# A change to a kernel

A Trainium2 kernel in raw Bass. Each change is traced through the code before it is run; then its result is given, and at the end why.

## The inputs

From the reference program:

~~~python
D_MODEL = 1024
BATCH = 1
SEQ = 512
DEPTH = 2
N_EVEN = (DEPTH + 1) // 2
N_ODD = DEPTH // 2
D_PLE = 256
D_FF = 4 * D_MODEL
DN_ALPHA = (2.0 * DEPTH) ** 0.25
DN_BETA = (8.0 * DEPTH) ** -0.25
LN_EPS = 1e-5
NEG = -1e30
A_HEADS = 4
A_DH = D_MODEL // 8
A_W = A_HEADS * A_DH
A_CONV = 4
A_CHUNK = 64
B_HEADS = 8
B_DH = 64
B_W = B_HEADS * B_DH
B_KV = 2
B_HPG = B_HEADS // B_KV
B_KVW = B_KV * B_DH
B_CMP_LEN = 32
B_CMP_STRIDE = 16
B_CMP_HID = 128
B_SEL_BLK = 64
B_SEL_N = 16
B_WIN = 512
B_QBLK = 64
C_HEADS = 8
C_DN = 128
C_DR = 64
C_DV = 128
C_QL = 512
C_KVL = 256
C_IDX_HEADS = 8
C_IDX_DH = 64
C_IDX_DR = 32
C_TOPK = 256
C_QBLK = 128
ROPE_BASE = 10000.0
EVEN_SIZES = (A_W, A_W, A_W, A_W, A_HEADS, A_HEADS, B_W, B_KVW, B_KVW, B_KVW, B_KVW, B_KVW, B_KVW, 3 * B_HEADS)
ODD_SIZES = (C_QL, C_KVL, C_DR, C_IDX_DH, C_IDX_HEADS)
D_MIX = D_MODEL
CHUNK = 128
A_GROUPS = 4
A_WIDTH = D_MIX // 4
A_HEAD = A_WIDTH // A_GROUPS
B_GROUPS = 4
B_WIDTH = D_MIX // 4
CONV_W = 3
def setup_inputs(seed=0):
    out = dict(first_inputs(seed))
    for name, value in second_inputs(seed + 1).items():
        if name != "x":
            out[name + "_2"] = value
    return out
def setup_inputs(seed=0):
    import zlib
    import numpy as np
    out = dict(_drawn_inputs(seed))
    spreads = {}
    factors = {'e_a_i_b': 8.0,
     'e_a_norm': 8.0,
     'e_b_cmp_pos': 8.0,
     'e_b_cmp_w1': 5.015,
     'e_b_cmp_w2': 2.897,
     'e_b_g_b': 8.0,
     'o_q_norm': 8.0,
     'o_kv_norm': 8.0,
     'o_ik_g': 8.0,
     'o_ik_b': 8.0}
    for name, (base, spread) in spreads.items():
        noise = np.random.default_rng([zlib.crc32(name.encode()), seed]).standard_normal(out[name].shape)
        drawn = base * np.exp(spread * noise) if base else spread * noise
        out[name] = __import__('jax').numpy.asarray(drawn.astype(out[name].dtype))
    for name, factor in factors.items():
        out[name] = (out[name] * factor).astype(out[name].dtype)
    return out
~~~

## The kernel

This version passes the check below. Parts that the changes do not touch are left out, as marked.

~~~python
from contextlib import ExitStack
import numpy as np
import concourse.bass as bass
from concourse import mybir
F = mybir.dt.float32
R = mybir.dt.float32r
B = mybir.dt.bfloat16
I32 = mybir.dt.int32
ACT = mybir.ActivationFunctionType
ALU = mybir.AluOpType
AX = mybir.AxisListType.X
T, D, DFF, DFF2 = 512, 1024, 4096, 2816
NT = T // 128
# ... lines 14 to 22 left out
P_CONV, P_QN, P_KVN, P_CV2, P_GN, P_BS, P_POS = 0, 32, 36, 38, 50, 58, 66
# ... lines 24 to 31 left out
    def at(self, *name):
        if self.known is None:
            return None
        sem, value = self.known[name]
        return sem, self.sems[sem], value
# ... lines 37 to 53 left out
    def wait_ge(self, event):
        if event is None:
            return
        name, sem, value = event
        if value > self.passed.get(name, 0):
            self.eng.wait_ge(sem, value)
            self.passed[name] = value
# ... lines 61 to 69 left out
        before, self.tenant[b], self.place[key] = self.tenant[b], key, b
# ... lines 71 to 97 left out
class Handover:
# ... lines 99 to 101 left out
    def next(self, kind):
        self.kind, self.round = kind, self.round + 1
    def updated(self, tt, c):
# ... lines 105 to 107 left out
        if self.kind == "none":
            self.pending.add(tt)
            return
        self.mean(tt)
        self.half.add(tt)
# ... lines 113 to 116 left out
    def finish(self, tt):
        if tt in self.half:
# ... lines 119 to 122 left out
            self.pending.add(tt)
    def turn(self, tt):
        self.finish(tt)
        if tt in self.pending and self.kind != "final":
            self.pending.remove(tt)
            self.turn_(tt)
            self.moved.add(tt)
# ... lines 130 to 152 left out
        self.n, self.view, self.halves, self.before, self.after = n, view, halves, before, after
        self.unit, self.name, self.items = None, None, []
class Item:
    def __init__(self, tag, load, halves, before, k0, kn, low, unit=None, p=None):
        self.tag, self.load, self.halves, self.before, self.k0, self.low, self.unit, self.p = tag, load, halves, before, k0, low, unit, p
        self.cols = kn - k0, load.view.shape[2]
class Plan:
    def __init__(self):
        self.loads, self.items, self.raw_at, self.split_at, self.pair, self.half = [], [], {}, {}, 0, 0
        self.wide, self.after, self.share = False, None, 0
    def pairs(self, n):
        out = []
        for _ in range(n):
# ... lines 166 to 171 left out
        before = [self.raw_at[x] for x in halves if x in self.raw_at]
# ... lines 173 to 181 left out
        before = sorted({self.split_at[x] for x in halves if x in self.split_at})
# ... lines 183 to 194 left out
    def units(self, tag, keys):
        units, loaded = [], set()
# ... lines 197 to 204 left out
        for i, p in product_order(len(units)):
            u = units[i]
            if i not in loaded:
                loaded.add(i)
# ... lines 209 to 246 left out
        plan.wide, plan.after = True, ("even", "odd")[i]
# ... lines 248 to 291 left out
def memory(nc, k):
    def sb(name, shape, dt=F):
        return nc.alloc_sbuf_tensor(name, shape, dt)
    k.con, k.par = sb("con", [128, C_N]), sb("par", [128, P_N])
# ... lines 296 to 299 left out
    k.xh, k.xl = sb("xh", [128, 8, T], R), sb("xl", [128, 8, T], R)
# ... lines 301 to 304 left out
    k.hi = [sb(f"whi{i}", [128, SLOT], R) for i in range(2)]
# ... lines 306 to 335 left out
    def wide():
        with ExitStack() as sc:
# ... lines 338 to 351 left out
            s.x = {p: [x[:, kk:kk + 4, t] for x in (k.xh, k.xl)] for p, kk, t in ((1, 0, early), (2, 4, early), (3, 0, late), (4, 4, late))}
            s.x.update({p: [x[:, p - 5, :, :] for x in (s.ah, s.al)] for p in (5, 6, 7)})
# ... lines 354 to 361 left out
    def odd():
        with ExitStack() as sc:
# ... lines 364 to 367 left out
            s.krT, s.kiT = tmp("krT", [128, T]), tmp("kiT", [128, T])
# ... lines 369 to 373 left out
            s.qi, s.o = s.qo[:, :, :].rearrange("p a (b c) -> p (a b) c", c=T), s.qo
# ... lines 375 to 384 left out
    def mixer(l):
        with ExitStack() as sc:
# ... lines 387 to 398 left out
            s.cv = k.par[:, P_CV2 + 6 * l:P_CV2 + 6 * l + 6].rearrange("p (j c) -> p j c", c=2)
# ... lines 400 to 436 left out
def tensor_program(nc, k):
    pe, M, at, made, ring, con = Engine(nc.tensor), nc.tensor, k.at, k.made, k.ring, k.con
    xh, xl, ident, idb, cmb = k.xh, k.xl, k.ident, k.idb, k.cmb
    x = (xh, xl)
    slots = Slots(k.plan.items, lambda j: None)
    def take(key, keep=False):
        before = ring.take(key, keep)
# ... lines 444 to 465 left out
    def turned(tt):
        pe.wait_ge(at("xl", ho.round, tt))
# ... lines 468 to 532 left out
    def tm_part(j, kr, bank, key, tt, src, nk, need, n, turns=True, last=False):
# ... lines 534 to 537 left out
        for kk in range(*kr):
            if need:
                pe.wait_ge(at(*need(kk, tt)))
            i = mm3(bank[:, 0:n], src[0][:, kk, s], src[1][:, kk, s], wh[:, kk - kr[0], :], wl[:, kk - kr[0], :],
                    kk == 0, kk == nk - 1)
        names = [("made", key)] if kr[1] == nk else []
# ... lines 544 to 547 left out
    def tm(tag, name, c0, c1, src, nk=8, need=None, early=False, turns=True, after=None, turn_after=1):
        for c in range(c0, c1, 512):
            n = min(512, c1 - c)
            key = [(*name, c, tt) for tt in range(NT)]
            if early and c + 512 >= c1:
                parts = k_items(nk)
                for tts in ((0, 1), (2, 3)):
                    for tt in tts:
                        take(key[tt], True)
                    for p, kr in enumerate(parts):
                        j = slots.get(tag, 0 if tts[0] else p)
                        for tt in tts:
                            tm_part(j, kr, ring.of(key[tt]), key[tt], tt, src, nk, need, n, last=tt == 3)
                            if kr[1] == nk:
# ... lines 562 to 573 left out
            for kr in k_items(nk):
                j = slots.get(tag)
                for tt in range(NT):
                    tm_part(j, kr, ring.of(key[tt]), key[tt], tt, src, nk, need, n, turns, tt == NT - 1)
                    if kr[1] == nk:
# ... lines 579 to 605 left out
    def run(units):
        for _ in units:
            pass
    def even():
# ... lines 610 to 616 left out
        for kk in range(8):
            i = mm3(bank[0:96, :], wh[:, kk, :], wl[:, kk, :], xh[:, kk, :], xl[:, kk, :], kk == 0, kk == 7)
        i.then_inc(*made.inc(("made", ("e_g",)), ("used", j)))
        slots.done()
        run(tm_units("e_vs", ("e_vs",), 256, x))
# ... lines 622 to 653 left out
        run(qk0)
# ... lines 655 to 662 left out
        run(qk1)
        made.so_far(("e", "compressed"))
        def memory():
            yield from fm_units("e_qk", [[("qk", 4), ("qk", 5)], [("qk", 6), ("qk", 7)]], x)
            for c in range(2304, 3328, 256):
                yield from tm_units("e_vo", ("e_vo", c), 256, x)
# ... lines 669 to 703 left out
        units = memory()
# ... lines 705 to 715 left out
        items, N = e.items, len(e.items)
# ... lines 717 to 759 left out
        for n in range(N + 2):
            if n < N:
# ... lines 762 to 765 left out
            if 0 <= n - 1 < N:
                second(n - 1)
            if 0 <= n - 2 < N:
                third(n - 2)
        run(units)
# ... lines 771 to 822 left out
    def odd():
# ... lines 824 to 826 left out
        def to_fm(name, nf, src, f0):
            for f in range(nf):
                bank = take((name, f))
                for t in range(NT):
                    i = M.transpose(bank[:, t * 128:t * 128 + 128], src(t, f), ident)
                i.then_inc(*made.inc(("made", (name, f))))
            pe.wait_ge(at(name, nf - 1))
        pe.wait_ge(at("cq"))
        to_fm("cq turned", 4, lambda t, f: o.z[:, t, f * 128:(f + 1) * 128], 0)
        def turn_keys(name, n):
            pe.wait_ge(at(name))
            bank = take((name, "turned"))
            for tt in range(NT):
                i = M.transpose(bank[:, tt * 128:(tt + 1) * 128], o.kk[:, tt, n, :], ident)
            i.then_inc(*made.inc(("made", (name, "turned"))))
        def turn_query(name, tt, src):
            pe.wait_ge(at(name, tt))
            bank = take((name, "turned", tt))
            for f in range(4):
                i = M.transpose(bank[:, f * 128:(f + 1) * 128], src[:, f * 128:(f + 1) * 128], ident)
            i.then_inc(*made.inc(("made", (name, "turned", tt))))
        def turn_index_query(tt):
            turn_query("iq", tt, o.ro[:, tt % 2, :])
        def turn_rotated(tt):
            turn_query("q", tt, o.rq[tt % 2])
        def work():
            for n in range(2):
                j = slots.get("o_qn")
                for m in range(4):
                    key = ("qn", 4 * n + m)
                    fm_product(j, m, take(key), key, x, slice(0, T), 4, None, m == 3)
                    if m == 3:
                        slots.done()
                    if m % 2:
                        turn_rotated(2 * n + m // 2)
                    yield
            j = slots.get("o_uk")
            wh, wl = weights(j)
            for f in range(8):
                bank = take(("kn", f))
                for kk in range(2):
                    i = mm3(bank[:, :], wh[:, kk, f * 128:(f + 1) * 128], wl[:, kk, f * 128:(f + 1) * 128],
                            xh[:, 4 + kk, :], xl[:, 4 + kk, :], kk == 0, kk == 1)
                i.then_inc(*made.inc(("made", ("kn", f)), *([("used", j)] if f == 7 else [])))
                if f == 7:
                    slots.done()
                if f % 2:
                    yield
            for c in (0, 512):
                j = slots.get("o_uv")
                wh, wl = weights(j)
                for tt in range(NT):
                    s = slice(tt * 128, tt * 128 + 128)
                    bank = take(("va", c, tt))
                    for kk in range(2):
                        i = mm3(bank[:, :], xh[:, 4 + kk, s], xl[:, 4 + kk, s], wh[:, kk, :], wl[:, kk, :], kk == 0, kk == 1)
                    i.then_inc(*made.inc(("made", ("va", c, tt)), *([("used", j)] if tt == 3 else [])))
                    if tt == NT - 1:
                        slots.done()
                    if tt % 2:
                        yield
        units = work()
        for tt, _ in enumerate(tm_units("o_tm", ("iq",), 512, x, 4)):
            if tt > 1:
                turn_index_query(tt - 2)
        for tt, _ in enumerate(tm_units("o_tm", ("q",), 512, x, 4)):
# ... lines 893 to 904 stand in the diff
                ps = slice((hh % 2) * 64, (hh % 2) * 64 + 64)
                bank = take(("is", q, hh))
# ... lines 907 to 913 stand in the diff
                    next(units)
        run(units)
        pe.wait_ge(at("va", 512, 3))
        N = NT * 8
        def first(n):
            q, hh = n // 8, n % 8
            ps, nk, s = slice((hh % 2) * 64, (hh % 2) * 64 + 64), (q + 1) * 128, slice(q * 128, q * 128 + 128)
            bank = take(("os", n))
            pe.wait_ge(at("mb", q))
            M.matmul(bank[:, 0:nk], o.qn[:, hh, s], o.kn[:, hh, 0:nk], start=True, stop=False)
            M.matmul(bank[:, 0:nk], o.qr[ps, hh // 2, s], o.krT[ps, 0:nk], start=False, stop=False)
            M.matmul(bank[:, 0:nk], idb[:, :], o.mb[:, q, 0:nk], start=False,
                     stop=True).then_inc(*made.inc(("made", ("os", n))))
        def second(n):
            nk = (n // 8 + 1) * 128
            bank = take(("ot", n))
            pe.wait_ge(at("oP", n))
            for kk in range(0, nk, 128):
                i = M.transpose(bank[0:128, kk:kk + 128], o.P[:, n % 3, kk:kk + 128], ident)
            i.then_inc(*made.inc(("made", ("ot", n))))
        def third(n):
            q, hh = n // 8, n % 8
            nk = (q + 1) * 128
            pe.wait_ge(at("oPT", n))
            if hh == 0:
                for c in range(2):
                    take(("oo", q, c), True)
            bank = ring.of(("oo", q, hh // 4))
            for kk in range(0, nk, 128):
                i = M.matmul(bank[:, (hh % 4) * 128:(hh % 4 + 1) * 128], o.PT[0:128, n % 2, kk:kk + 128],
                             o.va[:, kk // 128, hh * 128:(hh + 1) * 128], start=(kk == 0), stop=(kk + 128 >= nk))
            i.then_inc(*made.inc(("oPT used", n)))
            if hh == 7:
                for c in range(2):
                    ring.drop(("oo", q, c))
                ho.pending.add(q)
                if q:
                    ho.turned(q - 1)
        ho.next("o")
        for n in range(N + 3):
            if n < N:
                first(n)
            if 0 <= n - 2 < N:
                second(n - 2)
            if 0 <= n - 3 < N:
                third(n - 3)
        made.so_far(("end", "odd", "pe"))
        ho.turned(NT - 1)
        ho.next("ln")
        tm("o_out", ("o_out",), 0, D, x, early=True, after=residual)
    def mixer(l):
        s = k.mixer[l]
        fm("l_fm", [[("lf", l, 6), ("lf", l, 7)], [("lf", l, 8), ("lf", l, 9)]], x)
        ho.next("rms")
        tm("l_gm", ("gm", l), 0, 512, x)
        def token_mix():
            pe.wait_ge(at("uv", l))
            pe.wait_ge(at("wsr", l))
            for g in range(4):
                bank = take(("mix", l, g))
                M.matmul(bank[:, 0:256].rearrange("p (n d) -> p n d", d=64), s.wsr[:, g, :],
# ... lines 975 to 1013 left out
        units = fm_units("l_fm", [[("lg", l, 4), ("lg", l, 5)]], x)
# ... lines 1015 to 1026 left out
        run(units)
# ... lines 1028 to 1036 left out
        for hh in range(4):
# ... lines 1038 to 1049 left out
def scalar_program(nc, k):
    act, A, at, done, ring = Engine(nc.scalar), nc.scalar, k.at, k.act, k.ring
    xh, xl, par, eps, rs, mv = k.xh, k.xl, k.par, k.eps, k.rs, k.mv
    def split(j):
# ... lines 1054 to 1056 left out
        raw, hi, _ = split_views(k, item)
        act.wait_ge(at("sum of", j) if item.p in (4, 5, 6, 7) else at("raw", item.load.n))
        for before in item.before:
# ... lines 1060 to 1072 left out
    def turn_tile(key, tt, nf):
        for f in range(0, nf, 4):
            act.wait_ge(at("made", (*key, f)))
            A.activation(xh[:, f:f + 4, tt * 128:(tt + 1) * 128], ring.of((*key, f))[:, :].rearrange("p (f t) -> p f t", f=4),
                         ACT.Copy).then_inc(*done.inc(("xh", key, f)))
    def keep(tt):
# ... lines 1079 to 1081 left out
        for n in range(2):
            key = ("turn", ho.round, tt, 4 * n)
            act.wait_ge(at("xl", ho.round, tt, 4 * n))
# ... lines 1085 to 1149 left out
    def units(tag, blocks, product, finish, rest=None):
# ... lines 1151 to 1190 left out
    def run(units):
        for _ in units:
            pass
    def split_out(key, dst, name, scale=None):
        act.wait_ge(at("made", key))
        if scale is None:
            A.activation(dst, ring.of(key)[:, :], ACT.Copy).then_inc(*done.inc(name))
        else:
            A.activation(dst, ring.of(key)[:, :], ACT.Copy, scale=scale).then_inc(*done.inc(name))
# ... lines 1200 to 1210 left out
    def even():
# ... lines 1212 to 1214 left out
        for f in range(8):
            act.wait_ge(at("xT", f // 2))
            A.activation(xh[:, f, :], e.qk[:, f, :], ACT.Copy).then_inc(*done.inc(("x hi", f)))
# ... lines 1218 to 1251 left out
        run(tm_units("e_vs", ("e_vs",), e_vs))
# ... lines 1253 to 1271 left out
        run(fm_units("e_qk", [[("qk", 0), ("qk", 1)]], use_qk))
# ... lines 1273 to 1275 left out
        run(fm_units("e_qk", [[("qk", 2), ("qk", 3)]], use_qk))
# ... lines 1277 to 1286 left out
        def memory():
            yield from fm_units("e_qk", [[("qk", 4), ("qk", 5)], [("qk", 6), ("qk", 7)]], use_qk)
            silu()
            for c in range(2304, 3328, 256):
                yield from tm_units("e_vo", ("e_vo", c), use_vo)
# ... lines 1292 to 1317 left out
            A.activation(xh[:, 4:8, 0:384], e.yb[:, :, 0:384], ACT.Copy).then_inc(*done.inc(("yb hi",)))
            yield
        units = memory()
        next(units)
        next(units)
        items, N = e.items, len(e.items)
# ... lines 1324 to 1345 left out
        def third(n):
# ... lines 1347 to 1352 left out
            if q == NT - 1:
                for r, c in ((slice(0, 64), slice(0, 128)), (slice(64, 128), slice(128, 256))):
                    A.activation(xh[r, 4 + f, s], o[r, c], ACT.Copy).then_inc(*done.inc(("yb hi 3", f, r.start)))
            else:
                A.activation(e.yb[0:64, f, s], o[0:64, 0:128], ACT.Copy).then_inc(*done.inc(("yb one", n)))
        for n in range(N + 2):
            if n < N:
# ... lines 1360 to 1363 left out
            if 0 <= n - 1 < N:
                second(n - 1)
            if 0 <= n - 2 < N:
                third(n - 2)
        run(units)
# ... lines 1369 to 1372 left out
    def tables():
        m = k.wide
        for n in range(2):
            for _ in range(4):
# ... lines 1377 to 1379 left out
    def mlp(i):
# ... lines 1381 to 1383 left out
        order = [u for a, _ in parts for u in k.blocks["up", i, a]]
# ... lines 1385 to 1448 left out
    def glu(l, which):
        s, g = k.wide, 2 * l + which
        parts = chunks(DFF2 // 128)
        order = [u for a, _ in parts for u in k.blocks["glu", g, a]]
# ... lines 1453 to 1497 left out
    def odd():
# ... lines 1499 to 1501 left out
            n = min(512, ODD_W - c)
            copy_out(key, o.z[:, tt, c:c + n], ring.of(key)[:, 0:n], ("z", c, tt))
        tm("o_in", ("o_in",), 0, 512, o_in)
        for tt in range(NT):
            act.wait_ge(at("o var", 0, tt))
            A.activation(rs[:, tt:tt + 1], mv[:, tt, 1:2], ACT.Sqrt, bias=eps[:, 0:1]).then_inc(*done.inc(("o root", 0, tt)))
        tm("o_in", ("o_in",), 512, ODD_W, o_in)
        for f in range(4):
            split_out(("cq turned", f), xh[:, f, :], ("cq hi", f), par[:, P_QN + f:P_QN + f + 1])
        act.wait_ge(at("ik var"))
        A.activation(rs[:, 8:12], mv[:, 8:12, 1], ACT.Sqrt, bias=eps[:, 0:1]).then_inc(*done.inc(("ik root",)))
        scale = 192 ** -0.5
        def turn_query(name, tt, dst, result, sc):
            key = (name, "turned", tt)
            copy_out(key, dst[:, :, tt * 128:(tt + 1) * 128], ring.of(key)[:, :].rearrange("p (f t) -> p f t", f=4), (result, tt), scale=sc)
        def turn_index_query(tt):
            turn_query("iq", tt, o.qi, "qi", 1.0)
        def turn_rotated(tt):
            turn_query("q", tt, o.qr, "qr", scale)
        def index_query(key, tt):
            if tt > 1:
                turn_index_query(tt - 2)
                act.wait_ge(at("iq", tt - 2))
            copy_out(key, o.rt[:, tt % 2, :], ring.of(key)[:, :], ("iq raw", tt))
        def query(key, tt):
            copy_out(key, o.z[:, tt, 0:512], ring.of(key)[:, :], ("q raw", tt))
        def turn_keys(name, dst):
            key = (name, "turned")
            copy_out(key, dst[:, :], ring.of(key)[:, :], (name + "T",))
        def work():
            for n in range(2):
                slots.get("o_qn")
                for m in range(4):
                    if m == 3:
                        slots.done()
                        slots.prepare()
                    i = 4 * n + m
                    copy_out(("qn", i), o.qn[:, i, :], ring.of(("qn", i))[:, :], ("qn", i), scale=scale)
                    if m % 2:
                        turn_rotated(2 * n + m // 2)
                    yield
            slots.get("o_uk")
            for f in range(8):
                if f == 7:
                    slots.done()
                copy_out(("kn", f), o.kn[:, f, :], ring.of(("kn", f))[:, :], ("kn", f))
                if f % 2:
                    yield
            act.wait_ge(at("kr"))
            act.wait_ge(at("ik"))
            act.wait_ge(at("q", 3))
            for c in (0, 512):
                slots.get("o_uv")
                for tt in range(NT):
                    if tt == NT - 1:
                        slots.done()
                    copy_out(("va", c, tt), o.va[:, tt, c:c + 512], ring.of(("va", c, tt))[:, :], ("va", c, tt))
                    if tt % 2:
                        yield
        units = work()
        run(tm_units("o_tm", ("iq",), index_query))
# ... lines 1563 to 1576 stand in the diff
                key = ("is", q, hh)
                if (q, hh) >= (1, 2):
                    act.wait_ge(at("iw", *((q, hh - 2) if hh > 1 else (q - 1, hh + 6))))
# ... lines 1580 to 1585 stand in the diff
                    next(units)
        run(units)
        act.wait_ge(at("q", 3))
        N = NT * 8
        def first(n):
            q, hh = n // 8, n % 8
            nk, key = (q + 1) * 128, ("os", n)
            act.wait_ge(at("onm", n))
            if n >= 3:
                act.wait_ge(at("made", ("ot", n - 3)))
            A.activation(o.P[:, n % 3, 0:nk], ring.of(key)[:, 0:nk], ACT.Exp, bias=o.nm[:, n % 4:n % 4 + 1],
                         accum_out=o.rsum[:, q, hh:hh + 1]).then_inc(*done.inc(("free", key), ("oP", n)))
        def second(n):
            if n % 3 == 0:
                return
            nk, key = (n // 8 + 1) * 128, ("ot", n)
            if n >= 2:
                act.wait_ge(at("oPT used", n - 2))
            copy_out(key, o.PT[0:128, n % 2, 0:nk], ring.of(key)[0:128, 0:nk], ("oPT", n))
        def third(n):
            if n % 8 == 7:
                q = n // 8
                ho.pending.add(q)
                if q:
                    ho.turned(q - 1)
        ho.next("o")
        for n in range(N + 3):
            if n < N:
                first(n)
            if 0 <= n - 2 < N:
                second(n - 2)
            if 0 <= n - 3 < N:
                third(n - 3)
        barrier("odd")
        enter()
        ho.turned(NT - 1)
        ho.next("ln")
        tm("o_out", ("o_out",), 0, D, residual, early=True)
    def mixer(l):
        s = k.mixer[l]
        def l_fm(key):
            enter()
            i = key[2]
            if i < 8:
                copy_out(key, s.fz[:, i - 6, :], ring.of(key)[:, :], ("fz", l, i - 6))
        fm("l_fm", [[("lf", l, 6), ("lf", l, 7)], [("lf", l, 8), ("lf", l, 9)]], l_fm)
        ho.next("rms")
        def l_gm(key, c, tt):
            copy_out(key, s.uv[:, tt, :], ring.of(key)[:, :], ("gelu", l, tt), f=ACT.Gelu_apprx_tanh)
        tm("l_gm", ("gm", l), 0, 512, l_gm)
        act.wait_ge(at("uv var", l))
        A.activation(rs[:, 0:16], rs[:, 0:16], ACT.Sqrt).then_inc(*done.inc(("uv root", l)))
        pend = []
        def turn_qk(tt, c):
            key = ("qkt", l, c, tt)
            copy_out(key, s.qk[:, c * 4:c * 4 + 4, tt * 128:(tt + 1) * 128], ring.of(key)[:, :].rearrange("p (f t) -> p f t", f=4),
                     *([("qk turned", l)] if (c, tt) == (1, 3) else []))
        def ret(key, c, tt):
            c = (c - 1280) // 512
            if c < 2:
                if len(pend) > 1:
# ... lines 1647 to 1663 left out
        units = fm_units("l_fm", [[("lg", l, 4), ("lg", l, 5)]], lambda key: None)
# ... lines 1665 to 1669 left out
        run(units)
        for f in range(2):
            split_out(("lt", l, f), xh[:, f, :], ("y hi", l, f))
        for hh in range(4):
            split_out(("lt", l, 2 + hh), xh[:, 2 + hh, :], ("y hi", l, 2 + hh), par[:, P_GN + 4 * l + hh:P_GN + 4 * l + hh + 1])
        for f in range(2):
            act.wait_ge(at("end", f"mixer{l}", "pe"))
            act.wait_ge(at("lconv", l, f))
            A.activation(xh[:, 6 + f, :], s.yb[:, f, :], ACT.Copy).then_inc(*done.inc(("y hi", l, 6 + f)))
# ... lines 1679 to 1689 left out
def vector_program(nc, k):
    dve, V, at, done, ring = Engine(nc.vector), nc.vector, k.at, k.dve, k.ring
    xh, xl, par, con, h, gb = k.xh, k.xl, k.par, k.con, k.h, k.gb
# ... lines 1693 to 1728 left out
    def mean(tt):
# ... lines 1730 to 1736 left out
        else:
            V.bn_aggr(mv[:, tt, :], st[:, tt, :, :]).then_inc(*done.inc())
            dve.wait_ge(done.now())
            V.scalar_tensor_tensor(var, m, m, var, ALU.mult, ALU.add).then_inc(*done.inc(("var", ho.round, tt)))
    def scale(tt):
# ... lines 1742 to 1745 left out
        if ho.kind == "ln":
            dve.wait_ge(at("centred", ho.round, tt))
            V.scalar_tensor_tensor(x, x, r, gb[:, 1, :], ALU.mult, ALU.add).then_inc(*done.inc(("scaled", ho.round, tt)))
# ... lines 1749 to 1754 left out
    def turn(tt):
        turn_tile(("turn", ho.round, tt), tt, 8, ("xl", ho.round, tt))
        if ho.kind == "rms":
            zused[tt % 2] = ("turn", ho.round, tt, 4)
    def turn_tile(key, tt, nf, name):
        kept = key[0] == "turn" and key[1] in WIDE
        for f in range(0, nf, 4):
            hi, lo = [x[:, f:f + 4, tt * 128:(tt + 1) * 128] for x in (xh, xl)]
            dve.wait_ge(at("xh", key, f))
            V.tensor_tensor(lo, ring.of((*key, f))[:, :].rearrange("p (f t) -> p f t", f=4), hi.bitcast(F),
                            ALU.subtract).then_inc(*done.inc((*name, f) if kept else ("free", (*key, f)), name))
    def operands():
# ... lines 1767 to 1771 left out
        V.tensor_tensor(w.s1, c, d, ALU.add).then_inc(*done.inc(("sum of x", r, 5)))
# ... lines 1773 to 1781 left out
        hi, lo = k.wide.x[p]
# ... lines 1783 to 1842 left out
    def units(tag, blocks, product, finish, rest=None):
# ... lines 1844 to 1857 left out
    def add_bank(u, p, t):
# ... lines 1859 to 1861 left out
        V.tensor_tensor(t, t, ring.of(key)[:, 0:256 * u.n], ALU.add).then_inc(*done.inc(
# ... lines 1863 to 1867 left out
    def residual(scale_h, scale_y, final):
        def then(key, c, tt):
# ... lines 1870 to 1872 left out
            if scale_h is not None:
                V.scalar_tensor_tensor(x, x, scale_h, y, ALU.mult, ALU.add).then_inc(*done.inc(*names))
            else:
                V.scalar_tensor_tensor(x, y, scale_y, x, ALU.mult, ALU.add).then_inc(*done.inc(*names))
# ... lines 1877 to 1897 left out
    def run(units):
        for _ in units:
            pass
    def split_out(key, hi_event, hi, lo, name, scale=None):
        dve.wait_ge(hi_event)
        if scale is None:
            V.tensor_tensor(lo, ring.of(key)[:, :], hi.bitcast(F), ALU.subtract).then_inc(*done.inc(("free", key), name))
        else:
            V.scalar_tensor_tensor(lo, ring.of(key)[:, :], scale, hi.bitcast(F), ALU.mult,
                                   ALU.subtract).then_inc(*done.inc(("free", key), name))
# ... lines 1908 to 1918 left out
    def rope(x, o, c, s, t, heads, half, *names):
# ... lines 1920 to 1929 left out
        V.tensor_tensor(o2, t[:, 0], t[:, 1], ALU.add).then_inc(*done.inc(*names))
# ... lines 1931 to 1933 left out
    def even():
# ... lines 1935 to 1937 left out
        for f in range(8):
            dve.wait_ge(at("x hi", f))
            V.tensor_tensor(xl[:, f, :], e.qk[:, f, :], xh[:, f, :].bitcast(F), ALU.subtract).then_inc(*done.inc(("x", f)))
# ... lines 1941 to 1966 left out
        for n in range(2):
# ... lines 1968 to 1971 left out
            for g in range(2):
                for odd in range(2):
                    u = e.kvT[g * 64:(g + 1) * 64, n, :]
                    c0 = P_POS + n * 32 + odd * 16
                    pos = par[g * 64:(g + 1) * 64, c0:c0 + 16]
                    for hf in range(2):
                        src = u.rearrange("p (m l two) -> p l m two", l=8, two=2)[:, :, hf:hf + 31, odd]
                        V.tensor_tensor(blk[odd * 64:(odd + 1) * 64, hf * 8:(hf + 1) * 8, g, 0:31], src,
                                        pos[:, hf * 8:(hf + 1) * 8].unsqueeze(2).to_broadcast([64, 8, 31]),
                                        ALU.add).then_inc(*done.inc(("windows", n)))
        slots.skip("e_g", 1)
        dve.wait_ge(at("r_f"))
        V.tensor_scalar_add(e.r_i, e.r_i, par[0:4, P_IB:P_IB + 1])
        V.tensor_scalar_add(e.r_f, e.r_f, par[0:4, P_FB:P_FB + 1]).then_inc(*done.inc(("r_f bias",)))
# ... lines 1986 to 1992 left out
        V.tensor_tensor_scan(e.r_b, e.r_one, e.r_ls, 0.0, ALU.mult, ALU.add).then_inc(*done.inc())
# ... lines 1994 to 2002 left out
        V.tensor_tensor(e.r_b, e.r_b, e.r_M, ALU.add).then_inc(*done.inc(("r_bM",)))
        run(tm_units("e_vs", ("e_vs",), lambda key, tt: None))
        dve.wait_ge(at("made", ("gts",)))
        V.tensor_tensor(e.gts[:, :, :], ring.of(("gts",))[:, 0:96].rearrange("p (t g) -> p t g", g=24),
                        bcast(par[:, P_GB:P_GB + 24], NT, 24), ALU.add).then_inc(*done.inc(("free", ("gts",)), ("gts bias",)))
        cv = par[:, P_CONV:P_CONV + 32].rearrange("p (i j) -> p i j", j=4)
        def use_qk(key):
# ... lines 2010 to 2015 left out
            for j in (2, 1, 0):
# ... lines 2017 to 2019 left out
                V.scalar_tensor_tensor(r[:, s:], p[:, 0:T - s], cv[:, i, j:j + 1], r[:, s:], ALU.mult, ALU.add).then_inc(*done.inc(*names))
# ... lines 2021 to 2029 left out
        run(qk0)
# ... lines 2031 to 2037 left out
        run(qk1)
# ... lines 2039 to 2046 left out
        def memory():
            yield from fm_units("e_qk", [[("qk", 4), ("qk", 5)], [("qk", 6), ("qk", 7)]], use_qk)
            for c in range(2304, 3328, 256):
                yield from tm_units("e_vo", ("e_vo", c), use_vo)
# ... lines 2051 to 2101 left out
            hi, lo = xh[:, 4:8, 0:384], xl[:, 4:8, 0:384]
            V.tensor_tensor(lo, e.yb[:, :, 0:384], hi.bitcast(F), ALU.subtract).then_inc(*done.inc(("yb split",)))
            yield
        units = memory()
# ... lines 2106 to 2112 left out
        items, N = e.items, len(e.items)
# ... lines 2114 to 2149 left out
        def third(n):
# ... lines 2151 to 2155 left out
            if q == NT - 1:
                for r, c in ((slice(0, 64), slice(0, 128)), (slice(64, 128), slice(128, 256))):
                    dve.wait_ge(at("yb hi 3", f, r.start))
                    V.tensor_tensor(xl[r, 4 + f, s], o[r, c], xh[r, 4 + f, s].bitcast(F),
# ... lines 2160 to 2163 left out
        for n in range(N + 2):
            if n < N:
                first(n)
            next(units, None)
            if n < N:
# ... lines 2169 to 2171 left out
            if 0 <= n - 1 < N:
                second(n - 1)
            if 0 <= n - 2 < N:
                third(n - 2)
        run(units)
# ... lines 2177 to 2181 left out
    def tables():
# ... lines 2183 to 2191 left out
        for n in range(2):
# ... lines 2193 to 2196 left out
            V.tensor_scalar(ang[:, 1], ang[:, 0], 1.0 / (2 * np.pi), 0.25 if n == 0 else 0.0, ALU.mult, ALU.add).then_inc(*done.inc())
            dve.wait_ge(done.now())
            V.tensor_scalar(ang[:, 1], ang[:, 1], big, None, ALU.add).then_inc(*done.inc())
# ... lines 2200 to 2203 left out
            V.scalar_tensor_tensor(ang[:, 2], ang[:, 1], -c1, ang[:, 0], ALU.mult, ALU.add).then_inc(*done.inc())
            dve.wait_ge(done.now())
            V.scalar_tensor_tensor(ang[:, 2], ang[:, 1], -c2, ang[:, 2], ALU.mult, ALU.add).then_inc(*done.inc())
            dve.wait_ge(done.now())
            V.scalar_tensor_tensor(ang[:, 2], ang[:, 1], -c3, ang[:, 2], ALU.mult, ALU.add).then_inc(*done.inc(("left", n)))
# ... lines 2209 to 2215 left out
    def mlp(i):
# ... lines 2217 to 2219 left out
        order = [u for a, _ in parts for u in k.blocks["up", i, a]]
# ... lines 2221 to 2249 left out
        def gate(key, c, tt):
# ... lines 2251 to 2256 left out
            V.tensor_tensor(x, x, g, ALU.add).then_inc(*done.inc(("gate used", i, c, tt), ("h", ho.round, tt, c)))
# ... lines 2258 to 2260 left out
    def glu(l, which):
        s, g = k.wide, 2 * l + which
        parts = chunks(DFF2 // 128)
        order = [u for a, _ in parts for u in k.blocks["glu", g, a]]
# ... lines 2265 to 2305 left out
    def odd():
# ... lines 2307 to 2316 left out
        def root(tt, slot):
# ... lines 2318 to 2321 left out
            V.scalar_tensor_tensor(var, m, m, var, ALU.mult, ALU.add).then_inc(*done.inc(("o var", slot, tt)))
# ... lines 2323 to 2336 left out
        for f in range(4):
            split_out(("cq turned", f), at("cq hi", f), xh[:, f, :], xl[:, f, :], ("cq turned", f), par[:, P_QN + f:P_QN + f + 1])
        for tt in range(NT):
            dve.wait_ge(at("z", 512, tt))
            V.bn_stats(st[:, 8 + tt, 0, :], z[:, tt, 832:896]).then_inc(*done.inc())
            dve.wait_ge(done.now())
            V.bn_aggr(mv[:, 8 + tt, :], st[:, 8 + tt, 0:1, :]).then_inc(*done.inc(("ik var",)))
        r = rs[:, 8:12]
        V.tensor_scalar(o.wi[:, :, :], z[:, :, 896:904], 8 ** -0.5 * 64 ** -0.5, None, ALU.mult).then_inc(*done.inc(("wi",)))
        dve.wait_ge(at("ik root"))
        V.reciprocal(r, r).then_inc(*done.inc())
        dve.wait_ge(done.now())
        for tt in range(NT):
            ik = z[:, tt, 832:896]
            V.tensor_scalar(ik, ik, mv[:, 8 + tt, 0:1], rs[:, 8 + tt:9 + tt], ALU.subtract, ALU.mult).then_inc(*done.inc())
        ik = z[:, :, 832:896]
        dve.wait_ge(done.now())
        V.tensor_tensor(ik, ik, bcast(par[:, P_IKG:P_IKG + 64], NT, 64), ALU.mult).then_inc(*done.inc())
        dve.wait_ge(done.now())
        V.tensor_tensor(ik, ik, bcast(par[:, P_IKB:P_IKB + 64], NT, 64), ALU.add).then_inc(*done.inc(("ik",)))
        dve.wait_ge(done.now())
        dve.wait_ge(at("cs", 1))
        rope(ik, kk[:, :, 1, 0:64], k.cs[:, 0, :, 32:48], k.cs[:, 1, :, 32:48], o.rsc[:, :, 0:4, 0:16], 4, 16)
        V.tensor_copy(kk[:, :, 1, 32:64], ik[:, :, 32:64]).then_inc(*done.inc())
        dve.wait_ge(done.now())
        V.tensor_copy(kk[:, :, 1, 64:128], kk[:, :, 1, 0:64]).then_inc(*done.inc(("ki",)))
        def index_query(key, tt):
            x = o.rt[:, tt % 2, :].rearrange("p (h d) -> p h d", d=64)
            y = o.ro[:, tt % 2, :].rearrange("p (h d) -> p h d", d=64)
            dve.wait_ge(at("iq raw", tt))
            if tt > 1:
                dve.wait_ge(at("made", ("iq", "turned", tt - 2)))
            rope(x[:, :, 0:32], y[:, :, 0:32], bcast(k.cs[:, 0, tt, 32:48], 8, 16), bcast(k.cs[:, 1, tt, 32:48], 8, 16),
                 o.rsc[:, :, :, 0:16], 8, 16)
            V.tensor_copy(y[:, :, 32:64], x[:, :, 32:64]).then_inc(*done.inc(("iq", tt)))
        def work():
            for n in range(2):
                slots.get("o_qn")
                for m in range(4):
                    if m == 3:
                        slots.done()
                        slots.prepare()
                    yield
            slots.get("o_uk")
            for f in range(8):
                if f == 7:
                    slots.done()
                if f % 2:
                    yield
            for c in (0, 512):
                slots.get("o_uv")
                for tt in range(NT):
                    if tt == NT - 1:
                        slots.done()
                    if tt % 2:
                        yield
        units = work()
        run(tm_units("o_tm", ("iq",), index_query))
        run(tm_units("o_tm", ("q",), lambda key, tt: None))
        for tt in range(NT):
            V.bn_stats(st[:, 4 + tt, 0, :], z[:, tt, 512:768]).then_inc(*done.inc())
            dve.wait_ge(done.now())
# ... lines 2399 to 2407 stand in the diff
            for hh in range(8):
                r, w = rl[:, hh % 2, 0:n], o.wi[:, q, hh:hh + 1]
                dve.wait_ge(at("relu i", q, hh))
                if hh == 0:
                    V.tensor_scalar(acc, r, w, None, ALU.mult).then_inc(*done.inc(("iw", q, hh)))
                else:
                    dve.wait_ge(at("iw", q, hh - 1))
                    V.scalar_tensor_tensor(acc, r, w, acc, ALU.mult, ALU.add).then_inc(*done.inc(("iw", q, hh)))
                yield
            d = acc[:, n - 128:n]
            dve.wait_ge(at("iw", q, 7))
            V.tensor_tensor(d, d, con[:, C_CM:C_CM + 128], ALU.add).then_inc(*done.inc(("isc", q)))
        def best_keys(q, c):
            n = (q + 1) * 128
            full, left, top, cn = isc[q], wkk[:, c, 0:n], o.m8[:, c, :], o.cn
            for r in range(16):
                dve.wait_ge(at("isc", q) if r == 0 else at("left over", q, r - 1))
                V.max(top, left if r else full).then_inc(*done.inc())
                dve.wait_ge(done.now())
                if r < 15:
                    V.match_replace(left, top, left if r else full, -3.0e38).then_inc(*done.inc(("left over", q, r)))
                    yield
            thr = top[:, 7:8]
            gt, eq = rl[:, 0, 0:n], rl[:, 1, 0:n]
            V.tensor_scalar(gt, full, thr, 0.0, ALU.is_gt, ALU.add, accum_out=cn[:, 0:1]).then_inc(*done.inc())
            dve.wait_ge(done.now())
            V.tensor_scalar(cn[:, 1:2], cn[:, 0:1], -1.0, 128.0, ALU.mult, ALU.add).then_inc(*done.inc())
            V.tensor_scalar(eq, full, thr, None, ALU.is_equal).then_inc(*done.inc())
            dve.wait_ge(done.now())
            V.tensor_tensor_scan(left, o.one[:, :].to_broadcast([128, n]), eq, 0.0, ALU.mult, ALU.add).then_inc(*done.inc())
            dve.wait_ge(done.now())
            V.scalar_tensor_tensor(left, left, cn[:, 1:2], eq, ALU.is_le, ALU.mult).then_inc(*done.inc())
            dve.wait_ge(done.now())
            V.tensor_tensor(gt, gt, left, ALU.add).then_inc(*done.inc())
            dve.wait_ge(done.now())
            V.tensor_scalar(gt, gt, -1.0, 1e30, ALU.add, ALU.mult).then_inc(*done.inc())
            d = gt[:, n - 128:n]
            dve.wait_ge(done.now())
            V.tensor_tensor(d, d, con[:, C_CM:C_CM + 128], ALU.min).then_inc(*done.inc())
            dve.wait_ge(done.now())
# ... lines 2448 to 2475 stand in the diff
            if n % 3:
                return
            nk, key = (n // 8 + 1) * 128, ("ot", n)
            if n >= 2:
                dve.wait_ge(at("oPT used", n - 2))
            copy_out(key, o.PT[0:128, n % 2, 0:nk], ring.of(key)[0:128, 0:nk], ("oPT", n))
        def third(n):
            if n % 8 != 7:
                return
            q = n // 8
            c = o.rsum[:, q, :]
            dve.wait_ge(at("oP", n))
            V.reciprocal(c, c).then_inc(*done.inc())
            dve.wait_ge(done.now())
            dve.wait_ge(at("oPT used", n))
            if q >= 2:
                dve.wait_ge(at("made", ("turn", ho.round, q - 2, 4)))
            for f in range(2):
                y = o.o[:, q % 2, f * 512:(f + 1) * 512].rearrange("p (h d) -> p h d", d=128)
                p = ring.of(("oo", q, f))[:, :].rearrange("p (h d) -> p h d", d=128)
                V.tensor_tensor(y, p, c[:, 4 * f:4 * f + 4].unsqueeze(2).to_broadcast([128, 4, 128]),
                                ALU.mult).then_inc(*done.inc(("free", ("oo", q, f)), ("scaled", ho.round, q)))
            ho.pending.add(q)
            if q:
                ho.turned(q - 1)
        ho.next("o")
        for n in range(N + 3):
            if n < N:
                first(n)
            next(best, None)
            if 0 <= n - 2 < N:
                second(n - 2)
            if 0 <= n - 3 < N:
                third(n - 3)
        barrier("odd")
        enter()
        ho.turned(NT - 1)
        ho.next("ln")
        tm("o_out", ("o_out",), 0, D, residual(ALPHA, None, True), early=True)
    def mixer(l):
        s = k.mixer[l]
        def l_fm(key):
            i = key[2]
            if i < 8:
                return
            f = i - 8
            enter()
            dve.wait_ge(at("made", key))
            dve.wait_ge(at("fz", l, f))
            V.tensor_tensor(s.zz[:, f, :], s.fz[:, f, :], ring.of(key)[:, :], ALU.mult).then_inc(*done.inc(("free", key)))
            dve.wait_ge(done.now())
            V.tensor_scalar(s.yb[:, f, :], s.zz[:, f, :], s.cv[:, 2, f:f + 1], None, ALU.mult).then_inc(*done.inc())
            for j in (1, 0):
                t = 2 - j
                dve.wait_ge(done.now())
                V.scalar_tensor_tensor(s.yb[:, f, t:], s.zz[:, f, 0:T - t], s.cv[:, j, f:f + 1], s.yb[:, f, t:], ALU.mult,
                                       ALU.add).then_inc(*done.inc(("conv", l, f)))
        fm("l_fm", [[("lf", l, 6), ("lf", l, 7)], [("lf", l, 8), ("lf", l, 9)]], l_fm)
        ho.next("rms")
        tm("l_gm", ("gm", l), 0, 512, lambda key, c, tt: None)
# ... lines 2536 to 2552 left out
        V.tensor_tensor(vv, vv, bcast(par[:, P_VN + 256 * l:P_VN + 256 * (l + 1)], NT, 256), ALU.mult).then_inc(*done.inc(("uv", l)))
        dve.wait_ge(at("ws", l))
        V.tensor_tensor(s.wsr[:, :, :], s.wsr[:, :, :], bcast(con[:, C_TRI:C_TRI + 128], 4, 128), ALU.mult).then_inc(*done.inc(("wsr", l)))
        def token_mix():
            for g in range(4):
                key = ("mix", l, g)
                dve.wait_ge(at("made", key))
                V.scalar_tensor_tensor(s.ya[:, :, g * 64:(g + 1) * 64], ring.of(key)[:, 0:256].rearrange("p (n d) -> p n d", d=64),
                                       par[:, P_BS + 4 * l + g:P_BS + 4 * l + g + 1], s.uv[:, :, g * 64:(g + 1) * 64], ALU.add,
# ... lines 2562 to 2615 left out
        units = fm_units("l_fm", [[("lg", l, 4), ("lg", l, 5)]], use_gate)
# ... lines 2617 to 2628 left out
        run(units)
        gated(3)
        for f in range(2):
            split_out(("lt", l, f), at("y hi", l, f), xh[:, f, :], xl[:, f, :], ("y", l, f))
        for hh in range(4):
            f = 2 + hh
            split_out(("lt", l, f), at("y hi", l, f), xh[:, f, :], xl[:, f, :], ("y", l, f), par[:, P_GN + 4 * l + hh:P_GN + 4 * l + hh + 1])
        for f in range(2):
            dve.wait_ge(at("y hi", l, 6 + f))
            V.tensor_tensor(xl[:, 6 + f, :], s.yb[:, f, :], xh[:, 6 + f, :].bitcast(F), ALU.subtract).then_inc(*done.inc(("y", l, 6 + f)))
# ... lines 2639 to 2649 left out
def gpsimd_program(nc, k):
    pool, G, at, done, I = Engine(nc.gpsimd), nc.gpsimd, k.at, k.pool, k.I
# ... lines 2652 to 2656 left out
        raw, hi, lo = split_views(k, item)
# ... lines 2658 to 2680 left out
    def rope(x, o, c, s, t, half, *names):
# ... lines 2682 to 2691 left out
        G.tensor_tensor(o2, t[:, 0], t[:, 1], ALU.add).then_inc(*done.inc(*names))
# ... lines 2693 to 2743 left out
        after = I["mix_norm_2"][l:l + 1, :]
# ... lines 2745 to 2752 left out
    def odd():
# ... lines 2754 to 2759 left out
        G.tensor_copy(o.kk[:, :, 0, 64:128], o.kk[:, :, 0, 0:64]).then_inc(*done.inc(("kr",)))
# ... lines 2761 to 2811 left out
def sync_program(nc, k):
    sp, S, at, I = Engine(nc.sync), nc.sync, k.at, k.I
# ... lines 2814 to 2819 left out
        for before in x.before:
# ... lines 2821 to 2840 left out
    S.dma_start(k.par[:, :], I["par"]).then_inc(*k.landed["con"].inc(("con",)))
# ... lines 2842 to 2849 left out
    k.I, k.out, k.at, k.landed = I, out, values.at, {}
# ... lines 2851 to 2870 left out
    for hh in range(4):
# ... lines 2872 to 2877 left out
    for hh in range(4):
# ... lines 2879 to 2885 left out
def layout(x):
# ... lines 2887 to 2891 left out
    par = np.concatenate([
# ... lines 2893 to 2899 left out
    assert par.shape == (128, P_N)
    w = f["e_w_in"][0]
    at = np.cumsum([0, 512, 512, 512, 512, 4, 4, 512, 128, 128, 128, 128, 128, 128, 24])
# ... lines 2903 to 2908 left out
    g = {
        "con": con, "con2": k2, "par": par,
# ... lines 2911 to 2926 left out
def kernel(**inputs):
    import concourse.bacc as _bacc
    from concourse.bass_utils import run_bass_kernel_spmd as _run
    arrays = layout(inputs)
    known = None
    for _ in range(2):
# ... lines 2933 to 2938 left out
~~~

## The check

Each version is built for the chip and then run in the instruction-level simulator with its race detector on. The run must end, and the outputs must be finite and agree with the reference within bounds. A version can fail by a data race, a semaphore race, a deadlock, NaN or inf, wrong values, a read of memory that it has not written, or a refusal by the build. The simulator fills memory that was never written with NaN and refuses most reads of bytes that still belong to an earlier tile. The race detector takes semaphore waits and drains, with what follows from them, as order. Queue order serves between TensorE's matmuls and transposes, except in the row-tile case below; on another engine it does not order a compute instruction's write after an earlier compute instruction's read, whatever the distance. It also counts as data races, when nothing orders them, two engines on one PSUM bank and 32-partition quadrant, reads included; two matmuls from different row tiles of one tiling mode into one bank and quadrant; and two Pool instructions in which different Q7 cores both read or both write the same 16 partitions, the cores being counted from each operand's start partition. A wait on an engine's compute instruction covers its earlier compute instructions. Most reads of SBUF or PSUM bytes last written under another tensor's name are refused, padding included.

## Change 1, to the kernel above

~~~diff
--- before.py
+++ after.py
@@ -893,12 +893,7 @@
             if tt < 2:
                 turn_index_query(tt + 2)
         turn_keys("ki", 1)
-        next(units)
-        pe.wait_ge(at("ckv"))
-        to_fm("kv turned", 2, lambda t, f: o.z[:, t, 512 + f * 128:512 + (f + 1) * 128], 4)
         turn_keys("kr", 0)
-        pe.wait_ge(at("kiT"))
-        pe.wait_ge(at("qi", 3))
         def index_scores(q):
             n = (q + 1) * 128
             for hh in range(8):
@@ -907,7 +902,12 @@
                 M.matmul(bank[:, 0:n], o.qi[ps, hh // 2, q * 128:(q + 1) * 128], o.kiT[ps, 0:n],
                          start=True, stop=True).then_inc(*made.inc(("made", ("is", q, hh))))
                 yield
+        pe.wait_ge(at("kiT"))
+        pe.wait_ge(at("qi", 3))
         run(index_scores(1))
+        next(units)
+        pe.wait_ge(at("ckv"))
+        to_fm("kv turned", 2, lambda t, f: o.z[:, t, 512 + f * 128:512 + (f + 1) * 128], 4)
         for q in (2, 3):
             for hh, _ in enumerate(index_scores(q)):
                 if hh % 4 == 3:
@@ -1563,14 +1563,11 @@
         for tt, _ in enumerate(tm_units("o_tm", ("q",), query)):
             if tt < 2:
                 turn_index_query(tt + 2)
+        turn_keys("ki", o.kiT)
+        turn_keys("kr", o.krT)
         for tt in range(NT):
             act.wait_ge(at("o var", 1, tt))
             A.activation(rs[:, 4 + tt:5 + tt], mv[:, 4 + tt, 1:2], ACT.Sqrt, bias=eps[:, 0:1]).then_inc(*done.inc(("o root", 1, tt)))
-        turn_keys("ki", o.kiT)
-        next(units)
-        for f in range(2):
-            split_out(("kv turned", f), xh[:, 4 + f, :], ("kv hi", f), par[:, P_KVN + f:P_KVN + f + 1])
-        turn_keys("kr", o.krT)
         def index_scores(q):
             n = (q + 1) * 128
             for hh in range(8):
@@ -1580,6 +1577,9 @@
                 copy_out(key, o.rl[:, hh % 2, 0:n], ring.of(key)[:, 0:n], ("relu i", q, hh), f=ACT.Relu)
                 yield
         run(index_scores(1))
+        next(units)
+        for f in range(2):
+            split_out(("kv turned", f), xh[:, 4 + f, :], ("kv hi", f), par[:, P_KVN + f:P_KVN + f + 1])
         for q in (2, 3):
             for hh, _ in enumerate(index_scores(q)):
                 if hh % 4 == 3:
@@ -2399,9 +2399,6 @@
             root(tt, 1)
         for tt in range(NT):
             scale_rows(tt, 512, 768, 1, ("ckv",))
-        next(units)
-        for f in range(2):
-            split_out(("kv turned", f), at("kv hi", f), xh[:, 4 + f, :], xl[:, 4 + f, :], ("kv turned", f), par[:, P_KVN + f:P_KVN + f + 1])
         dve.wait_ge(at("made", ("kr", "turned")))
         def index_scores(q):
             n, acc = (q + 1) * 128, isc[q]
@@ -2448,28 +2445,29 @@
             V.tensor_copy(o.mb[:, q, 0:n], gt).then_inc(*done.inc(("mb", q)))
             yield
         run(index_scores(1))
+        next(units)
         best = best_keys(1, 0)
+        for _ in range(4):
+            next(best)
+        for f in range(2):
+            split_out(("kv turned", f), at("kv hi", f), xh[:, 4 + f, :], xl[:, 4 + f, :], ("kv turned", f), par[:, P_KVN + f:P_KVN + f + 1])
         for q in (2, 3):
             for hh, _ in enumerate(index_scores(q)):
                 next(best, None)
                 if hh % 4 == 3:
                     next(units)
         run(best)
-        def two_at_once():
-            a, b = best_keys(2, 0), best_keys(3, 1)
-            for _ in a:
-                next(b)
-                yield
-            yield from b
-        best = two_at_once()
-        for _ in units:
-            next(best, None)
-        N, ready = NT * 8, {0, 1}
+        run(best_keys(2, 0))
+        best = best_keys(3, 1)
+        for _ in range(8):
+            next(best)
+        run(units)
+        N, ready = NT * 8, {0, 1, 2}
         def first(n):
             q, nk, key = n // 8, (n // 8 + 1) * 128, ("os", n)
             while q not in ready:
                 if next(best, "no more") == "no more":
-                    ready.update((2, 3))
+                    ready.add(3)
             dve.wait_ge(at("made", key))
             V.tensor_reduce(o.nm[:, n % 4:n % 4 + 1], ring.of(key)[:, 0:nk], AX, ALU.max, negate=True).then_inc(*done.inc(("onm", n)))
         def second(n):
~~~

### Trace

**Step 1. Hunks in order.**
- PE, first two hunks: one `next(units)`, the wait on `ckv` and `to_fm("kv turned", 2, ...)` move from before `turn_keys("kr", 0)` to after `run(index_scores(1))`. The waits on `kiT` and `("qi", 3)` now stand just before that run. This touches the PSUM ring order, the reads of `o.z[:, t, 512:768]`, and one unit of `o_qn`.
- ACT, next two hunks: both `turn_keys` now come before the `o root` activations. `next(units)` and the two `kv turned` split copies follow `run(index_scores(1))`.
- DVE, `next(units)` and the `kv turned` splits leave the place before `index_scores`. `best_keys(1, 0)` gets four steps, then come the splits into `xl[:, 4 + f, :]`.
- DVE, `two_at_once` is replaced by `run(best_keys(2, 0))`, then `best_keys(3, 1)` with eight steps, then `run(units)`. `ready` starts as `{0, 1, 2}`.

**Step 2. Order of ring takes on PE, and a possible cycle.**
PE now takes `("ki","turned")`, `("kr","turned")`, eight `("is",1,hh)`, one `qn` bank, then `("kv turned",0)` and `("kv turned",1)`. ACT consumes `ki`, `kr`, eight `relu i`, one `qn`, then the two `kv hi`. DVE runs `index_scores(1)`, `next(units)`, four steps of `best`, then the splits.

Could a wait point backwards? `ckv` is incremented by `scale_rows` on DVE before `dve.wait_ge(at("made", ("kr", "turned")))`. That wait needs only PE's `kr` transposes, which now precede PE's wait on `ckv`. ACT's `o root` waits on `("o var", 1, tt)`, whose `bn_stats` come before anything that needs `kr`. DVE's split waits on `kv hi`, which waits on PE's `made`. PE's wait for `ckv` is met early. No cycle appears in the printed lines. The body of `take` is left out, but the three engines keep one relative order.

**Step 3. Do the `kn` products see the split of kv?**
`mm3(..., xh[:, 4 + kk, :], xl[:, 4 + kk, :], ...)` has no wait on `kv turned` next to it, but `to_fm` ends with `pe.wait_ge(at(name, nf - 1))`, here PE's wait on `("kv turned", 1)`. The split increments `("free", key)` and its own name in one instruction, so reuse of those PSUM banks supplies an order too. After the two `kv` takes PE makes 16 `is` takes and 4 `qn` takes. PSUM has eight banks, so both kv banks are plausibly retaken before the first `kn`. The ring's body is omitted, but the printed counts give no reason to suspect this read.

**Step 4. The removed cover for `z`.**
Previously PE's kv transposes preceded `kr`, so DVE's wait on `made kr turned` also covered their reads of `z`. Now `index_scores(1)` writes `isc[1]`, and `best_keys(1, 0)` writes `wkk`, with kv reads possibly pending. Whether `isc` or `wkk` overlays `z` is decided in lines left out. This stays open and the verdict does not rest on it.

**Step 5. Stepping `best_keys(1, 0)` by hand.**
The loop `for r in range(16)` yields after `match_replace` for `r < 15`, which gives 15 yields, r = 0 to 14. The 16th `next` performs the last `V.max` and then the whole tail. It writes `gt, eq = rl[:, 0, 0:n], rl[:, 1, 0:n]` with n = 256, copies to `o.mb` and yields.

Before the change, the loop over q = 2, 3 gave 16 calls of `next(best, None)`. The 16th came at q = 3, hh = 7, after `("iw", 3, 7)` was issued. By then DVE had waited for the last `relu i`.

After the change, four calls come first. Loop trip i is call 4 + i:
- First trip, q = 2, hh = 0: call 5, r = 4.
- Trip 8, q = 2, hh = 7: call 12, r = 11.
- Trip 12, q = 3, hh = 3: call 16, the tail.

So the tail is issued after `("iw", 3, 3)` and before the DVE handles hh = 4.

**Step 6. Who else uses `rl` at that moment?**
ACT writes `copy_out(key, o.rl[:, hh % 2, 0:n], ..., ("relu i", q, hh), f=ACT.Relu)` after `act.wait_ge(at("iw", q, hh - 2))` for hh > 1. For (3, 4) it waits on `("iw", 3, 2)` and writes `rl[:, 0, 0:512]`. For (3, 5) it waits on `("iw", 3, 3)` and writes `rl[:, 1, 0:512]`. DVE reads its operand as `rl[:, hh % 2, 0:n]` after waiting on `relu i`, so DVE's `rl` must be the same buffer as `o.rl`, although its assignment is not printed.

Does anything order the tail against those two writes? The tail's waits are `("left over", 1, 14)` and `done.now()`, all DVE's own events. DVE's last ACT wait concerning `rl` was `("relu i", 3, 3)`. ACT's wait on `("iw", 3, 2)` refers to an instruction before the tail. Nothing joins `gt`'s write of `rl[:, 0, 0:256]` with the relu for (3, 4), nor `eq`'s with the relu for (3, 5). The engines are independent and meet only through semaphores, as the Trainium skill's architecture page states. The two writes overlap in bytes and are unordered.

**Step 7. Consequence in values.**
If ACT writes (3, 4) first, the tail overwrites its first 256 columns. DVE then accumulates mask numbers near -1e30 into `isc[3]`. If ACT writes in the middle of the tail, the mask of q = 1 is damaged. Wrong values may follow, but the race exists on every schedule.

**Step 8. Remaining DVE places.**
`run(best_keys(2, 0))` follows `run(best)`, after all relus have been consumed, so its use of `rl` is safe. `best_keys(3, 1)` has eight steps and then continues by the `next(best, None)` of the loop over n, with `ready.add(3)` reached in `first` on exhaustion. The tails no longer share `rl` or `cn` between two live generators. `next(units)` counts agree on the three engines: one plus four.

**Step 9. Weighing.**
The build has no new operand form to refuse, and no deadlock cycle is visible. The unordered writes to `rl` at q = 3, hh = 3 against ACT's relus for hh = 4 and 5 come first and do not depend on timing. The possible `z` overlay would be the same class. The forecast is that the race detector reports a data race on `rl` between the Vector and Scalar engines.

Verdict before the run: it fails with a data race (chance of passing: 4 in 100).

### Result

The version failed with a data race.

~~~text
RaceCondition: Single-core race (core 0)
WRITE(rl_o) without proper synchronization with prior op WRITE(rl_o) which is Activation instruction #628, but this WRITE is only synchronized with Activation instructions through #624.
Prior Instruction I-22654 : ACT Activation wait:S[s_made]>=541 out=[dt.float32@rl_o_set:[[1024, 128], [1, 512]]] in=[dt.float32@bank6_set:[[512, 128], [1, 512]], 0, 1, 0] func=ActivationFunctionType.Relu  update:S[s_act_out]++1
Current Instruction I-27718 : DVE TensorScalarPtr wait:S[s_dve_out]>=956 out=[dt.float32@rl_o_set:[[1024, 128], [1, 256]], dt.float32@gb_set+1712:[[2048, 128], [1, 1]]] in=[dt.float32@gb_set:[[2048, 128], [1, 256]], dt.float32@gb_set+1671:[[2048, 128], [1, 1]], 0] op0=AluOpType.is_gt reverse0=False op1=AluOpType.add reverse1=False apply_transpose=False is_tensor_scalar_addr=False is_scalar_tensor_tensor=False is_tensor_tensor_scan=False negate_second_output=False  update:S[s_dve_out]++1
~~~

## Trying a fix

Step 6 found this fault. Activation #628 (I-22654) writes 512 columns of `rl_o` from offset 0, the relu for (3, 4). I-27718 is `gt`'s 256-column `is_gt` write, synchronized only through #624. The tail must follow every relu's consumption; `run(best)` already stands there.

~~~diff
--- before.py
+++ after.py
@@ -2454,5 +2454,6 @@
         for q in (2, 3):
             for hh, _ in enumerate(index_scores(q)):
-                next(best, None)
+                if (q, hh) < (3, 3):
+                    next(best, None)
                 if hh % 4 == 3:
                     next(units)
~~~

Four early calls, eight in q = 2 and three in q = 3 make fifteen, ending at r = 14. `run(best)` then issues the tail after the Vector engine has waited for `relu i` (3, 7), so both `rl` writes are ordered. The early four steps and the new unit order stay. The loop's `next(units)` count is unchanged. Later code, such as the `best_keys(3, 1)` tail or the left-out ring order for kv, could still hide a second fault. Chance of passing: 86 in 100.

The patched version passed the check.

The passing run confirms that the `rl` writes are ordered and that the check finds no second fault; the patched version was not run on a chip. The patch cures the fault: `run(best)` issues the tail after the last relu is consumed. It moves only the tail, from q = 3, hh = 3 to after the loop: in the changed version the calls on the last four trips of q = 3 had nothing left to issue. The four early steps stay. The "must" of the try is too strict: waits that order the tail against the relus for (3, 4) and (3, 5), placed in the ACT program, would serve too. That #628 is the relu for (3, 4) is likely: left-out ACT code lies between.

## Why change 1 failed

Step 6 has the cause. The deciding rule comes from the message: two writes of the same bytes by two engines need a wait between them. The architecture page agrees, since engines meet only through semaphores. Before the change the loop made exactly 16 calls, so the tail came after hh = 7, when DVE had already waited for the last relu. A chip could corrupt `isc[3]` (not run).

The trace in hindsight. Steps 5 and 6 decided it: they give the trip on which the tail runs and the relus that nothing orders against it.

Step 3 is false in "16 `is` takes and 4 `qn` takes" before the first `kn`: seven `qn` takes remain after the kv takes, plus four `("q", "turned", tt)` takes. Its conclusion is not weakened.

Step 3 also leaned on the left-out ring body. Step 4 left a `z` overlay open: the message puts `full`, which is `isc[1]`, in `gb_set`. The place of `wkk` stays unprinted, but the patched version keeps that order and passes, so no race was found there. The second pair of step 6, `eq` against the relu for hh = 5, is likewise gone in the patched version.

To carry over. When a generator is advanced ahead of a loop that also steps it, recount which trip now reaches its tail. For every scratch buffer that the tail reads or writes, check that waits order it, one way or the other, against each conflicting access by another engine.
